# A change to a kernel

A Trainium2 kernel in raw Bass. Each change is traced through the code before it is run; then its result is given, and at the end why.

## The inputs

From the reference program:

~~~python
D_MODEL = 1024
BATCH = 1
SEQ = 256
DEPTH = 1
N_HEADS = 16
HEAD_DIM = 64
ATTN_WIDTH = N_HEADS * HEAD_DIM
MOBA_BLOCK = 256
MOBA_TOPK = 3
MOBA_QBLOCK = 32
SSD_EXPAND = 2
SSD_INNER = SSD_EXPAND * D_MODEL
SSD_HEAD_DIM = 64
SSD_HEADS = SSD_INNER // SSD_HEAD_DIM
SSD_GROUPS = 8
SSD_STATE = 128
SSD_CONV = 4
SSD_CHUNK = 256
SSD_GN = SSD_GROUPS * SSD_STATE
SSD_CONV_CH = SSD_INNER + 2 * SSD_GN
PEER_HEADS = 8
PEER_NKEYS = 128
PEER_EXPERTS = PEER_NKEYS * PEER_NKEYS
PEER_QDIM = 256
PEER_TOPK = 16
PEER_TBLOCK = 128
N_BRANCH = 2
EPS = 1e-6
IN_COLS = 3 * ATTN_WIDTH + SSD_INNER + SSD_CONV_CH + SSD_HEADS + N_BRANCH * D_MODEL
DEPTH_2 = 2
GRID_W = 64
CTX_LEN = 256
NA_HEADS = 8
NA_HEAD_DIM = 64
NA_WIDTH = NA_HEADS * NA_HEAD_DIM
NA_KH = 8
NA_KW = 16
HG_HEADS = 4
HG_KEY_DIM = 128
HG_VAL_DIM = 128
HG_KEY = HG_HEADS * HG_KEY_DIM
HG_VAL = HG_HEADS * HG_VAL_DIM
HG_CHUNK = 32
D_FF = 2816
CONV_W = 3
N_EVEN = (DEPTH_2 + 1) // 2
N_ODD = DEPTH_2 // 2
def setup_inputs(seed=0):
    out = dict(first_inputs(seed))
    for name, value in second_inputs(seed + 1).items():
        if name != "x":
            out[name + "_2"] = value
    return out
def setup_inputs(seed=0):
    import zlib
    import numpy as np
    out = dict(_drawn_inputs(seed))
    spreads = {}
    factors = {'norm1_g': 2.905,
     'q_norm_g': 8.0,
     'k_norm_g': 8.0,
     'conv_b': 3.471,
     'ssd_norm_g': 4.97,
     'norm2_g': 8.0,
     'ctx_2': 2.689,
     'norm_mix_w_2': 5.177,
     'norm_ffn_w_2': 6.795,
     'na_rpb_2': 8.0,
     'hg_lb_logits_2': 8.0,
     'hg_norm_w_2': 8.0,
     'od_conv_b_2': 64.0,
     'ffn_conv_b_2': 8.0,
     'final_norm_w_2': 8.149,
     'd_skip': 3.729}
    for name, (base, spread) in spreads.items():
        noise = np.random.default_rng([zlib.crc32(name.encode()), seed]).standard_normal(out[name].shape)
        drawn = base * np.exp(spread * noise) if base else spread * noise
        out[name] = __import__('jax').numpy.asarray(drawn.astype(out[name].dtype))
    for name, factor in factors.items():
        out[name] = (out[name] * factor).astype(out[name].dtype)
    return out
~~~

## The kernel

This version passes the check below. Parts that the changes do not touch are left out, as marked.

~~~python
import numpy as np
import concourse.bass as bass
from concourse import mybir
from contextlib import ExitStack
NRAW = 7
NSPLIT = 4
AHEAD = 3
PC = {}
def _columns():
    at = 0
    for name, n in [("norm1", 8), ("qg", 1), ("kg", 1), ("convw", 128), ("convb", 32), ("dtb", 1), ("alog", 1),
                    ("dskip", 16), ("ssdg", 16), ("norm2", 8), ("c", 16), ("adab", 96), ("nmix", 16),
# ... lines 13 to 17 left out
NPC = _columns()
# ... lines 19 to 27 left out
    def wait_ge(self, sem, n):
        if n > self.passed.get(id(sem), 0):
            self.passed[id(sem)] = n
            self.e.wait_ge(sem, n)
# ... lines 32 to 37 left out
class Banks:
    def __init__(self, ps, S):
        self.ps, self.S = ps, S
        self.n, self.at, self.held, self.use, self.units = [0] * 8, 0, set(), {}, {}
    def take(self, key, ids=range(8)):
        while self.at % 8 not in ids or self.at % 8 in self.held:
            self.at += 1
        b = self.at % 8
        self.at += 1
        self.held.add(b)
        self.use[key] = (b, self.n[b])
        self.n[b] += 1
        return self.ps[b]
# ... lines 51 to 55 left out
    def full(self, key, units):
        b, _ = self.use[key]
        self.held.discard(b)
        self.units[key] = units
        return self.S[f"full{b}"]
    def is_full(self, key):
        b, n = self.use[key]
        return self.S[f"full{b}"], n + 1
    def empty(self, key):
        return self.S[f"empty{self.use[key][0]}"]
    def is_empty(self, key):
        b, n = self.use[key]
        return self.S[f"empty{b}"], n + 1
class Stream:
    def __init__(self, m, S):
        self.m, self.S = m, S
        self.units, self.at, self.rank, self.split, self.low = [], {}, {}, [], []
        self.kinds, self.nlow = "V", {"V": 0, "G": 0}
        self.done, self.free, self.nused, self.marks = {}, {}, 0, {}
    def add(self, key, w, at, c0, width, whole=False):
        i = len(self.units)
        self.units.append((w, at, c0, width))
        self.at[key] = i
# ... lines 79 to 85 left out
    def mark(self, name):
        self.marks[name] = len(self.units)
    def raw(self, i):
        return self.m["raw"][:, i % NRAW, 0:self.units[i][3]]
    def hi(self, i):
        return self.m["wh"][:, self.rank[i] % NSPLIT, 0:self.units[i][3]]
    def lo(self, i):
# ... lines 93 to 98 left out
    def used(self, i):
        self.nused += 1
        self.done[i] = (self.S["used"], self.nused)
        return self.S["used"]
def build(nc, D, out):
# ... lines 104 to 111 left out
    with es:
        def sb(stack, name, shape, dt=f32):
            return stack.enter_context(nc.sbuf_tensor(name, shape, dt))
# ... lines 115 to 120 left out
        pcol, cst = sb(es, "pcol", [128, NPC]), sb(es, "cst", [128, 2, 128])
        modc, mab, small = sb(es, "modc", [128, 2, 48, 2]), sb(es, "mab", [128, 5, 8]), sb(es, "small", [128, 64])
        with ExitStack() as part:
            J1, sc1 = sb(part, "J1", [128, 4, 128]), sb(part, "sc1", [128, 9 * 256])
# ... lines 125 to 131 left out
        with ExitStack() as part:
            J2, sc2, x2t = sb(part, "J2", [128, 4, 128]), sb(part, "sc2", [128, 9 * 256]), sb(part, "x2", [128, 8, 256])
# ... lines 134 to 139 left out
        spill = nc.dram_tensor("x_scratch", (128, 2048), f32, kind="Internal").ap().rearrange("p (a b) -> p a b", b=256)
        ps = [es.enter_context(nc.psum_tensor(f"ps{i}", [128, 512], f32)) for i in range(8)]
        S = Sems(nc, es)
        B = Banks(ps, S)
        W = Stream(m, S)
        XA, XB, XC, XF = (xah, xal), (xbh, xbl), (xch, xcl), (xfh, xfl)
        def pc(name, i=0, n=1):
            return pcol[:, PC[name] + i:PC[name] + i + n]
        def view(t, off, a, b):
            return t[:, int(off * 256):int(off * 256) + a * b].rearrange("p (a b) -> p a b", b=b)
        def flat(x):
            return x.rearrange("p a b -> p (a b)")
        def pair(P):
            return P[:, :].rearrange("p (a b) -> p a b", b=256)
# ... lines 154 to 159 stand in the diff
        xT, hbuf, sq1, sqo = view(ar1, 0, 8, 256), view(ar1, 8, 8, 256), view(ar1, 16, 8, 256), view(ar1, 34, 8, 256)
        acc1 = sc1[:, 5 * 256:7 * 256]
        qT, kT, vtm = view(ar1, 16, 8, 256), view(ar1, 24, 8, 256), view(ar1, 32, 2, 1024)
        hrw, hs2, hrs = view(ar1, 40, 2, 512), view(ar1, 44, 2, 512), view(ar1, 48, 2, 512)
# ... lines 164 to 176 left out
        HA = view(arp, 0, 128, 256)
        pq, sco = view(arp, 64, 16, 256), arp[:, 80 * 256:96 * 256].rearrange("p (t s h k) -> p t s h k", t=2, s=2, h=8)
# ... lines 179 to 191 left out
        eq, lists = view(arp, 80, 128, 16), view(scp, 0, 3, 256)
# ... lines 193 to 197 left out
        x2 = x2t[:, :, :]
        hm = view(sc2, 6.5, 2, 128)
        xc, sqx, nbuf = view(ar2, 0, 8, 256), view(ar2, 8, 8, 256), view(ar2, 16, 8, 256)
# ... lines 201 to 209 left out
        bias = view(ar2, 24, 16, 256)
# ... lines 211 to 228 left out
        MO = {"so": CHUNKS[:4], "pv": [(0, c) for c in (0, 4, 1, 5, 2, 6, 3, 7, 8, 9, 10, 11)], "ff": CHUNKS[4:12]}
        MODN = {lc: n for n, lc in enumerate(MO["so"] + MO["pv"] + MO["ff"])}
        ACCS = {"so": acc1, "pv": accp, "ff": accf}
        def acc_of(stage, l, c):
            return accq if stage == "pv" and both(l, c) == 2 else ACCS[stage]
# ... lines 234 to 240 stand in the diff
            at += blocks
        def gated_tokens(n):
            return min(max(8 * (n - FIRST), 0), 256)
        def src_of(w, at, c0, width):
            return D[w][at, :, c0:c0 + width] if not isinstance(at, tuple) else D[w][at[0], at[1], :, c0:c0 + width]
        def weave(main, filler):
            for _ in main:
                next(filler, None)
# ... lines 249 to 255 left out
        root2, rstd, root8, rstd8 = small[:, 36:38], small[:, 38:40], small[:, 4:12], small[:, 12:20]
        def step_of(name, what, k):
            return S["norm_" + what], 8 * NORMS.index(name) + k + 1
# ... lines 259 to 266 left out
        def pe(e):
            t = Eng(e)
            mm, tp = nc.tensor.matmul, nc.tensor.transpose
            LOW, HIGH = range(4), range(4, 8)
            def product(o, w0, w1, x0, x1, start, stop, skip=False):
                mm(o, w0, x0, start=start, stop=False, skip_group_check=skip)
                mm(o, w0, x1, start=False, stop=False, skip_group_check=skip)
                return mm(o, w1, x0, start=False, stop=stop, skip_group_check=skip)
            def unit(key, w, at, c0, width, cols):
                i = W.add(key, w, at, c0, width)
                t.wait_ge(*W.ready(i))
                return i, *(v.rearrange("p (k c) -> p k c", c=cols) for v in (W.hi(i), W.lo(i)))
            def take(key, ids=range(8)):
                P = B.take(key, ids)
                t.wait_ge(*B.before(key))
                return P
            def tile(key, w, c, nk, x, need, ids=range(8), between=iter(())):
                P = take(key, ids)
                for half in range(2):
                    for k in range(0, nk, 8):
                        n = min(8, nk - k)
                        i, hi, lo = unit((key, half, k), w, c + half, k * 128, n * 128, 128)
                        for q in range(n):
                            need(k + q)
                            last = product(P[:, half * 256:half * 256 + 256], hi[:, q, :], lo[:, q, :], x[0][:, k + q, :],
                                           x[1][:, k + q, :], k + q == 0, k + q == nk - 1)
                        if half == 0 or k + n < nk:
                            last.then_inc(W.used(i), 1)
                        if half == 0 or (nk > 16 and k == 0):
                            next(between, None)
                last.then_inc(B.full(key, len(W.units)), 1)
                W.done[i] = B.is_full(key)
            def tile2(key, w, c, xs, need):
                P = take(key)
                i, hi, lo = unit((key, 0), w, c, 0, 1024, 128)
# ... lines 302 to 306 left out
                last.then_inc(B.full(key, len(W.units)), 1)
                W.done[i] = B.is_full(key)
            def rows(key, w, c0, xs, ids=range(8)):
                P = [take((key, n), ids) for n in range(len(xs))]
                for u in range(4):
                    i, hi, lo = unit((key, "w", u), w, 4 * c0 + u, 0, 1024, 512)
                    for n, (xh, xl) in enumerate(xs):
# ... lines 314 to 318 left out
                        if u == 3:
                            last.then_inc(B.full((key, n), len(W.units)), 1)
                    if u < 3:
                        last.then_inc(W.used(i), 1)
# ... lines 323 to 325 left out
            def mean(name, J, sq, ids=range(8)):
                P = take((name, "stat"), ids)
                for k in range(8):
                    t.wait_ge(*step_of(name, "sq", k))
                    for tt in range(2):
                        last = mm(P[:, tt:tt + 1], sq[:, k, tt * 128:tt * 128 + 128], J[:, 0:1], start=k == 0 and tt == 0,
                                  stop=k == 7, skip_group_check=True)
                last.then_inc(B.full((name, "stat"), len(W.units)), 1)
            def row(name, ids=range(8)):
                P = take((name, "row"), ids)
                t.wait_ge(S["rstd"], NORMS.index(name) + 1)
                for tt in range(2):
                    last = mm(P[:, tt * 128:tt * 128 + 128], rstd[:, tt:tt + 1].to_broadcast([128, 128]), ident, start=True, stop=True)
                last.then_inc(B.full((name, "row"), len(W.units)), 1)
# ... lines 340 to 355 stand in the diff
                P, kept = take(key), []
                for half in range(2):
                    o = P[:, half * 256:half * 256 + 256]
                    for k in range(0, nk, 8):
                        n = min(8, nk - k)
                        i, hi, lo = unit((key, half, k), w, c + half, k * 128, n * 128, 128)
                        for q in range(n if k + n < nk else n - 1):
                            need(k + q)
                            last = product(o, hi[:, q, :], lo[:, q, :], x[0][:, k + q, :], x[1][:, k + q, :],
                                           half == 0 and k + q == 0, False, skip=True)
                        if k + n < nk:
                            last.then_inc(W.used(i), 1)
# ... lines 368 to 372 left out
                for half, (i, o, hi, lo) in enumerate(kept):
                    last = product(o, hi, lo, x[0][:, nk - 1, :], x[1][:, nk - 1, :], False, True, skip=True)
                    if half == 0:
                        last.then_inc(W.used(i), 1)
                last.then_inc(B.full(key, len(W.units)), 1)
                W.done[i] = B.is_full(key)
            def modulation(stage, ids=range(8)):
                for l, c in MO[stage]:
# ... lines 381 to 383 left out
                    P = take(("mod", l, c), ids)
# ... lines 385 to 389 left out
                    last.then_inc(B.full(("mod", l, c), len(W.units)), 1)
                    yield
            def n1(k):
# ... lines 393 to 409 stand in the diff
            head_stat(7)
            xt = [tuple(x[:, :, tt * 128:tt * 128 + 128] for x in XA) for tt in range(2)]
            for c in range(2):
                run(rows(("v", c), "w_v", c, xt, range(6)))
            W.mark("attention")
            def scores(h):
                j, b0 = h // 2, 64 * (h % 2)
                P = take(("sc", h))
                t.wait_ge(S["hn"], 4 + j // 2 + 1)
                mm(P[:, 0:128], qT[b0:b0 + 64, j, 0:128], kT[b0:b0 + 64, j, 0:128], start=True, stop=True)
                mm(P[:, 128:384], qT[b0:b0 + 64, j, 128:256], kT[b0:b0 + 64, j, :], start=True, stop=True).then_inc(
                    B.full(("sc", h), len(W.units)), 1)
# ... lines 422 to 429 left out
            def values(h):
# ... lines 431 to 436 left out
                if h % 2:
                    last.then_inc(B.full(("av", j), len(W.units)), 1)
# ... lines 439 to 475 left out
            def ssd():
                for g in range(10):
# ... lines 478 to 491 left out
                    if 1 <= g < 9:
# ... lines 493 to 502 left out
                        last.then_inc(B.full(("yo", g - 1), len(W.units)), 1)
                    if g >= 2:
# ... lines 505 to 508 left out
                        mm(P[:, 0:256], J256, z[:, 256:512], start=False, stop=True).then_inc(B.full(("gn", g - 2), len(W.units)), 1)
# ... lines 510 to 531 left out
            mo = modulation("so", HIGH)
            def group(k):
                t.wait_ge(S["y_x"], k + 1)
            for i in range(4):
                tile(("so", i), "w_so", 2 * i, 16, XB, group, between=mo)
            def mixed(k):
                t.wait_ge(S["mix_x"], k // 2 + 1)
            for i in range(4):
                tile(("out", i), "w_out", 2 * i, 8, XA, mixed, between=mo)
            W.mark("spill")
            stat("n2", J1024, sqo)
            def n2(k):
# ... lines 544 to 552 stand in the diff
                u = W.add(("keys", s), "keys", s, 0, 1024, whole=True)
                wk = W.raw(u)
                for tt in range(2):
                    for hf in range(2):
                        key = ("ks", s, tt, hf)
                        P = take(key, HIGH)
                        t.wait_ge(*B.is_empty(("pq", 7)))
                        t.wait_ge(*W.loaded(u))
                        for a in range(4):
                            h = 4 * hf + a
                            last = mm(P[:, a * 128:a * 128 + 128], pq[:, 2 * h + s, tt * 128:tt * 128 + 128],
                                      wk[:, h * 128:h * 128 + 128], start=True, stop=True)
                        last.then_inc(B.full(key, len(W.units)), 1)
                        W.free[u] = B.is_full(key)
            def expert_in(key, i0):
                P = take(key)
                for half in range(2):
                    i, hi, lo = unit(("pu", i0 + half), "pu", i0 + half, 0, 1024, 128)
# ... lines 571 to 573 left out
                    if half == 0:
                        last.then_inc(W.used(i), 1)
                last.then_inc(B.full(key, len(W.units)), 1)
                W.done[i] = B.is_full(key)
            def gate(g):
# ... lines 579 to 585 left out
                last.then_inc(B.full(("gate", g), len(W.units)), 1)
            W.kinds = "G"
            for n in range(TURNS):
# ... lines 589 to 591 left out
                if n == FIRST - 1:
                    for s, src in enumerate(tables):
# ... lines 594 to 597 left out
                        last.then_inc(B.full(("list", s), len(W.units)), 1)
# ... lines 599 to 601 left out
            def expert_out(n):
                i, hi, lo = unit(("pv", n), "pv", n, 0, 1024, 1024)
                t.wait_ge(S["h_lo"], n + 1)
                for d in range(8):
                    c = slice(d * 128, d * 128 + 128)
                    o = Y[d // 2][:, (d % 2) * 256:(d % 2) * 256 + 256]
                    last = product(o, hi[:, 0, c], lo[:, 0, c], hh[:, n % 4, :], har[n // 32][:, n % 32, :], n == 0 and d % 2 == 0, n == 127,
                                   skip=True)
                    if n == 127 and d % 2:
                        last.then_inc(B.full(("y", d // 2), len(W.units)), 1)
                if n < 127:
                    last.then_inc(W.used(i), 1)
                else:
                    W.done[i] = B.is_full(("y", 3))
            mo = modulation("pv", HIGH)
            for i in range(128):
# ... lines 618 to 642 stand in the diff
            for i in range(4):
                tile2(("ek", i), "ev_k", i, (XA, XC), l0c)
            W.mark("bias")
            run(rows("nv", "ev_v", 0, x4))
            def neighbourhood():
                def turned(n):
                    P = take(("nt", n))
# ... lines 650 to 653 left out
                    last.then_inc(B.full(("nt", n), len(W.units)), 1)
                def scored(n):
# ... lines 656 to 658 left out
                    t.wait_ge(*B.is_empty(("eq", 1)))
# ... lines 660 to 662 left out
                def valued(n):
# ... lines 664 to 671 left out
                    if n % 4 == 3:
                        last.then_inc(B.full(("nav", n // 4), len(W.units)), 1)
# ... lines 674 to 757 left out
            def mixer_out(i, part):
                P = B[("eo", i)] if part else take(("eo", i))
                for half in range(2):
                    u, hi, lo = unit(("eo", i, half, part), "ev_out", 2 * i + half, 512 * part, 512, 128)
# ... lines 762 to 766 left out
                    if part == 0 or half == 0:
                        last.then_inc(W.used(u), 1)
                if part:
                    last.then_inc(B.full(("eo", i), len(W.units)), 1)
# ... lines 771 to 781 left out
            last.then_inc(B.full("head_stat", len(W.units)), 1)
            mixer_out(2, 0)
            for q in range(2):
                P = take(("os", q))
# ... lines 786 to 789 left out
                last.then_inc(B.full(("os", q), len(W.units)), 1)
            mixer_out(3, 0)
            for i in range(4):
                mixer_out(i, 1)
            late = modulation("ff")
            def ffn(l):
# ... lines 796 to 804 stand in the diff
                    t.wait_ge(S["g_x"], 22 * l + k + 1)
                last_tile(("down", l, 0), "ff_down", 8 * l, 22, XF, gated, late)
                for i in range(1, 4):
                    tile(("down", l, i), "ff_down", 8 * l + 2 * i, 22, XF, gated, between=late)
            ffn(0)
            stat("od", K1024, sqb)
            def od(k):
# ... lines 812 to 821 stand in the diff
                t.wait_ge(S["oy_x"], k + 1)
            for i in range(4):
                tile(("oo", i), "od_out", 2 * i, 8, XF, convolved)
            ffn(1)
            stat("fin", K1024, sqb)
        def act(e):
# ... lines 828 to 831 left out
            def halves(n):
                while made[0] < len(W.split) and W.split[made[0]] < n:
                    s = made[0]
                    i = W.split[s]
                    a.wait_ge(*W.loaded(i))
                    if s >= NSPLIT:
                        a.wait_ge(*W.done[W.split[s - NSPLIT]])
                    put(W.hi(i), W.raw(i), ACT.Copy).then_inc(S["high"], 1)
                    made[0] += 1
            def bank(key):
                halves(B.units[key] + AHEAD)
                a.wait_ge(*B.is_full(key))
# ... lines 844 to 846 left out
            def residual(name, i, key, x, sq):
                halves(B.units[key] + AHEAD)
# ... lines 849 to 852 left out
            def root(name):
                P = bank((name, "stat"))
                a.wait_ge(S["consts"], 1)
                put(root2, P[:, 0:2], ACT.Sqrt, bias=eps).then_inc(B.empty((name, "stat")), 1)
            def plain(name, k, buf, dst):
                a.wait_ge(*scaled_by(name, k))
                put(dst[0][:, k], buf[:, k], ACT.Copy).then_inc(S["norm_h"], 1)
# ... lines 860 to 874 stand in the diff
            for i in range(8):
                P = bank(("qk", i))
                a.wait_ge(S["hn"], i - 1)
                put(hrw[:, i % 2, :], P[:, :], ACT.Copy).then_inc(B.empty(("qk", i)), 1)
                a.wait_ge(*B.is_empty(("qk", i)))
# ... lines 880 to 889 left out
            def silus(i):
                a.wait_ge(*B.is_empty(("xbc", i)))
                for half in range(2):
                    y = xbcT[:, 2 * i + half, :]
                    put(y, y, ACT.Silu, bias=pc("convb", 2 * i + half)).then_inc(S["silu"], 1)
            for h in range(18):
# ... lines 896 to 900 left out
                if h < 16:
# ... lines 902 to 904 left out
                    if h >= 3:
                        a.wait_ge(*B.is_full(("turn", h - 3)))
                    put(aP[:, i, 0:128], aS[:, i, 0:128], ACT.Exp, bias=ast[:, i, 0:1], accum_out=ast[:, i, 2:3]).then_inc(own.up(), 1)
                    put(aP[:, i, 128:384], aS[:, i, 128:384], ACT.Exp, bias=ast[:, i, 1:2], accum_out=ast[:, i, 3:4]).then_inc(
# ... lines 909 to 913 left out
                if h < 16:
                    P = bank(("xbc", h))
                    for half in range(2):
                        j = 2 * h + half
                        put(xbcT[:, j, :], P[:, 256 * half:256 * half + 256], ACT.Copy, scale=pc("convw", 96 + j)).then_inc(S["tap"], 1)
# ... lines 919 to 1006 left out
            def one_hots(g):
                o = ones1[g % 2]
                if g >= 2:
                    a.wait_ge(*B.is_full(("gate", g - 2)))
                put(o[:, 0, :], iota, ACT.Abs, bias=minus[:, 4 * g:4 * g + 1]).then_inc(own.up(), 1)
                a.wait_ge(own.sem, own.n)
                put(o[:, 0, :], o[:, 0, :].bitcast(f32), ACT.Relu, scale=-1.0, bias=1.0).then_inc(S["one_a"], 1)
            def spread(g, n):
                done = 2 * n + 2
                Pv = B[("gate", g)][:, :].rearrange("p (t i) -> p i t", i=128)
                a.wait_ge(S["gate_v"], g + 1)
                put(HA[:, done:128, 4 * g:4 * g + 4], Pv[:, done:128, :], ACT.Copy).then_inc(B.empty(("gate", g)), 1)
            def high(n):
                if n >= 4:
                    halves(W.at[("pv", n - 3)] + 1 + AHEAD)
                    a.wait_ge(*W.done[W.at[("pv", n - 4)]])
# ... lines 1023 to 1026 left out
            for n in range(TURNS):
                T = gated_tokens(n)
# ... lines 1029 to 1032 left out
                two = HA[:, 2 * n:2 * n + 2, :]
                if T == 0:
                    put(two, pair(P), ACT.Gelu).then_inc(B.empty(("u", n)), 1)
                else:
                    if T < 256:
                        put(two[:, :, T:256], pair(P)[:, :, T:256], ACT.Gelu).then_inc(S["u_plain"], 1)
# ... lines 1039 to 1047 left out
                    if g + 2 < 64:
                        one_hots(g + 2)
                    spread(g, n)
            for i in range(128):
# ... lines 1052 to 1058 stand in the diff
                    a.wait_ge(*B.is_empty(("mod", 0, 1)))
                k, odd = divmod(i - CTX - 19, 2)
                if 0 <= k < 8 and odd:
                    shifted("nc", k, nbuf, XC, md(0, 0, k, 1))
            halves(W.at[("pv", 127)] + 1 + AHEAD)
            for j in range(4):
                residual("l0", j, ("y", j), x2, sqx)
            root("l0")
            for k in range(8):
                shifted("l0", k, nbuf, XA, md(0, 0, k))
            a.wait_ge(S["lb_sub"], 2)
            put(le, le, ACT.Exp).then_inc(S["lb_exp"], 1)
            for i in range(2):
                P = bank(("eq", i))
                nc.scalar.mul(flat(nq[:, 2 * i:2 * i + 2, :]), P[:, :], 0.125).then_inc(B.empty(("eq", i)), 1)
            for i in range(2):
                P = bank(("hq", i))
                put(flat(hq[:, 2 * i:2 * i + 2, :]), P[:, :], ACT.Silu).then_inc(B.empty(("hq", i)), 1)
# ... lines 1077 to 1175 left out
            for q in range(2):
                two = slice(2 * q, 2 * q + 2)
# ... lines 1178 to 1228 left out
        def dve(e):
# ... lines 1230 to 1232 left out
            recip, scan, copy, fill = nc.vector.reciprocal, nc.vector.tensor_tensor_scan, nc.vector.tensor_copy, nc.vector.memset
            made = [0]
            def lows(n):
                while made[0] < len(W.split) and W.split[made[0]] < n:
                    s = made[0]
                    i = W.split[s]
                    if W.low[s][0] == "V":
                        v.wait_ge(S["high"], s + 1)
                        tt_(W.lo(i), W.raw(i), W.hi(i).bitcast(f32), ALU.subtract).then_inc(S["lowV"], 1)
                    made[0] += 1
# ... lines 1243 to 1250 left out
            def scaled(name, k, x, g, buf):
                P = B[(name, "row")]
                v.wait_ge(*B.is_full((name, "row")))
                stt(buf[:, k, :], x[:, k, :], g, P[:, 0:256], ALU.mult, ALU.mult).then_inc(
                    S["norm_y"] if k < 7 else B.empty((name, "row")), 1)
            def plain_lo(name, k, buf, dst):
                v.wait_ge(*step_of(name, "h", k))
                tt_(dst[1][:, k], buf[:, k], dst[0][:, k].bitcast(f32), ALU.subtract).then_inc(S["norm_x"], 1)
# ... lines 1259 to 1261 left out
            def norm(name, x, g, buf, dst):
                rms(name)
                for k in range(8):
                    scaled(name, k, x, g(k), buf)
                    if k:
                        plain_lo(name, k - 1, buf, dst)
                plain_lo(name, 7, buf, dst)
# ... lines 1269 to 1279 left out
            def gain(n, l, o, c, g, sem):
                chunks_in(l, o)
                stt(mab[:, n, :], modc[:, l, o:o + 8, c], 1.0, pc(g, 8 * l, 8), ALU.add, ALU.mult).then_inc(sem, 1)
            def modulation(stage):
                v.wait_ge(S["cc"], 1)
                late = []
                def columns(l, c):
                    P, n2 = B[("mod", l, c)], both(l, c)
                    v.wait_ge(*B.is_full(("mod", l, c)))
                    tt_(modc[:, l, 4 * c:4 * c + 4, 0:n2], P[:, 0:8].rearrange("p (m c) -> p m c", c=2)[:, :, 0:n2],
                        pc("adab", 48 * l + 4 * c, 4).unsqueeze(2).to_broadcast([128, 4, n2]), ALU.add).then_inc(
                        B.empty(("mod", l, c)), 1)
                for l, c in MO[stage]:
                    n2, at, acc = both(l, c), [None, None], acc_of(stage, l, c)
                    for k in range(4):
# ... lines 1295 to 1297 left out
                        for kk in range(2):
                            for z in range(n2):
# ... lines 1300 to 1302 left out
                                if q == 0:
                                    if late and acc_of(stage, *late[0]) is acc:
                                        v.wait_ge(*B.is_full(("mod", *late[0])))
# ... lines 1306 to 1314 left out
                    late.append((l, c))
                    yield
                for l, c in late:
# ... lines 1318 to 1326 stand in the diff
                v.wait_ge(*B.is_empty(("hs", i)))
                recip(hrs[:, i % 2, :], hrs[:, i % 2, :]).then_inc(own.up(), 1)
                v.wait_ge(own.sem, own.n)
                stt(flat(base[:, 2 * (i % 4):2 * (i % 4) + 2, :]), hrw[:, i % 2, :], g, hrs[:, i % 2, :], ALU.mult, ALU.mult).then_inc(
                    S["hn"], 1)
            for i in range(8):
                lows(B.units[("qk", i)] + AHEAD)
# ... lines 1334 to 1339 left out
            def conv(i):
                P, at = B[("xbc", i)], [None, None]
                for k in (2, 1, 0):
                    for a in range(2):
# ... lines 1344 to 1347 left out
                        stt(y, P[:, a * 256:a * 256 + 256 - d], pc("convw", 32 * k + j), y, ALU.mult, ALU.add).then_inc(
                            B.empty(("xbc", i)) if end else own.up(), 1)
                        at[a] = (own.sem, own.n)
            for h in range(18):
# ... lines 1352 to 1363 left out
                if h < 16:
                    v.wait_ge(S["a_exp"], h + 1)
                    recip(ast[:, i, 4:6], ast[:, i, 2:4]).then_inc(own.up(), 1)
                    v.wait_ge(own.sem, own.n)
                    if h >= 3:
                        v.wait_ge(*B.is_full(("turn", h - 3)))
# ... lines 1370 to 1468 left out
            mo = modulation("so")
# ... lines 1470 to 1474 left out
            def mixed_lo(i):
                two = slice(2 * i, 2 * i + 2)
# ... lines 1477 to 1563 left out
            def one_hots(g):
                o2 = ones2[:, g % 2]
                if g >= 2:
                    v.wait_ge(*B.is_full(("gate", g - 2)))
# ... lines 1568 to 1571 left out
            def spread(g, n):
                done = 2 * n + 2
                Pv = B[("gate", g)][:, :].rearrange("p (t i) -> p i t", i=128)
                h4 = HA[:, 0:done, 4 * g:4 * g + 4]
                v.wait_ge(*B.is_full(("gate", g)))
                tt_(h4, Pv[:, 0:done, :], h4, ALU.mult).then_inc(S["gate_v"], 1)
# ... lines 1578 to 1582 left out
            for n in range(TURNS):
                T = gated_tokens(n)
# ... lines 1585 to 1600 left out
                if T:
                    two = HA[:, 2 * n:2 * n + 2, 0:T]
                    v.wait_ge(S["u_gelu"], n - FIRST)
                    tt_(two, pair(B[("u", n)])[:, :, 0:T], two, ALU.mult).then_inc(B.empty(("u", n)), 1)
            mo = modulation("pv")
            v.wait_ge(*B.is_full(("gate", 63)))
# ... lines 1607 to 1613 stand in the diff
                    gain(1, 0, 8, 1, "nmix", own.up())
                    chunks_in(0, 0)
                if i == CTX + 13:
                    rms("nc")
                k, odd = divmod(i - CTX - 19, 2)
                if 0 <= k < 8 and not odd:
                    scaled("nc", k, xc, mab[:, 1, k:k + 1], nbuf)
                if 0 <= k - 1 < 8 and odd:
# ... lines 1622 to 1628 stand in the diff
                for a in range(2):
                    k = 2 * j + a
                    tt_(x2[:, k, :], P[:, a * 256:a * 256 + 256], x2[:, k, :], ALU.add).then_inc(B.empty(("y", j)) if a else S["res"], 1)
            norm_shifted("l0", x2, lambda k: mab[:, 0, k:k + 1], nbuf, XA, 0, 0)
# ... lines 1633 to 1639 left out
            recip(oml, oml).then_inc(own.up(), 1)
# ... lines 1641 to 1644 left out
            fill(M1, 1.0).then_inc(own.up(), 1)
            fill(M2, 1.0)
            v.wait_ge(own.sem, own.n)
            fill(M1.rearrange("p (c w) -> p c w", w=32)[:, :, 0:1], 0.0).then_inc(own.up(), 1)
# ... lines 1649 to 1795 left out
            for q in range(2):
                two = slice(2 * q, 2 * q + 2)
# ... lines 1798 to 1890 left out
        def pool(e):
            p = Eng(e)
            made = [0]
            def lows(n):
                while made[0] < len(W.split) and W.split[made[0]] < n:
                    s = made[0]
                    i = W.split[s]
                    if W.low[s][0] == "G":
                        p.wait_ge(S["high"], s + 1)
                        nc.gpsimd.tensor_tensor(W.lo(i), W.raw(i), W.hi(i).bitcast(f32), ALU.subtract).then_inc(S["lowG"], 1)
                    made[0] += 1
            def one_hot(g):
                if g >= 2:
                    p.wait_ge(*B.is_full(("gate", g - 2)))
# ... lines 1905 to 1907 left out
            for n in range(TURNS):
                lows(B.units[("u", n)] + AHEAD)
# ... lines 1910 to 1914 left out
                    if g + 2 < 64:
                        one_hot(g + 2)
            lows(len(W.units))
# ... lines 1918 to 1928 stand in the diff
                    e.dma_start(dist, D["alibi"][:, :]).then_inc(S["ld_al"], 16)
                if i == at["dt"]:
                    s.wait_ge(*B.is_full(("sc", 15)))
                    e.dma_start(smask, D["smask"][:, :]).then_inc(S["ld_sm"], 16)
# ... lines 1933 to 1951 stand in the diff
                e.dma_start(out.rearrange(wide, b=256)[:, four], hb[:, four]).then_inc(S["out"], 16)
            s.wait_ge(S["out"], 32)
        block = es.enter_context(nc.Block())
# ... lines 1955 to 1978 left out
def layouts(i):
# ... lines 1980 to 2004 left out
    up = [i["ffn_w_up_2"][l].reshape(1024, 2, 22, 128).transpose(0, 2, 1, 3).reshape(1024, 5632) for l in range(2)]
# ... lines 2006 to 2010 left out
    def put(name, a):
        a = np.asarray(a)
        p[0:a.shape[0], PC[name]:PC[name] + a.shape[1]] = a
    put("norm1", _col(i["norm1_g"][0]))
    put("qg", np.tile(i["q_norm_g"][0], 2)[:, None])
# ... lines 2016 to 2048 left out
    hm = np.stack([same & (r[:, None] <= r[None]), same & (r[:, None] >= r[None])], 1)
# ... lines 2050 to 2057 left out
    row = np.arange(4)[None] - np.arange(4)[:, None] + 7
# ... lines 2059 to 2062 left out
def kernel(**inputs):
# ... lines 2064 to 2068 left out
    D = {k: nc.dram_tensor(f"in_{k}", a.shape, _mybir.dt.from_np(a.dtype), kind="ExternalInput").ap()
# ... lines 2070 to 2075 left out
~~~

## The check

Each version is built for the chip and then run in the instruction-level simulator with its race detector on. The run must end, and the outputs must be finite and agree with the reference within bounds. A version can fail by a data race, a semaphore race, a deadlock, NaN or inf, wrong values, a read of memory that it has not written, or a refusal by the build. The simulator fills memory that was never written with NaN and refuses most reads of bytes that still belong to an earlier tile. The race detector takes semaphore waits and drains, with what follows from them, as order. Queue order serves between TensorE's matmuls and transposes, except in the row-tile case below; on another engine it does not order a compute instruction's write after an earlier compute instruction's read, whatever the distance. It also counts as data races, when nothing orders them, two engines on one PSUM bank and 32-partition quadrant, reads included; two matmuls from different row tiles of one tiling mode into one bank and quadrant; and two Pool instructions in which different Q7 cores both read or both write the same 16 partitions, the cores being counted from each operand's start partition. A wait on an engine's compute instruction covers its earlier compute instructions. Most reads of SBUF or PSUM bytes last written under another tensor's name are refused, padding included.

## Change 1, to the kernel above

~~~diff
--- before.py
+++ after.py
@@ -154,6 +154,7 @@
         def md(l, o, k, c=0):
             return modc[:, l, o + k, c:c + 1]
         ident, iota = cst[:, 0, :], cst[:, 1, :]
+        share = small[:, 61:62]
         eps, onesc, cc, g8, nA = small[:, 63:64], small[:, 62:63], small[:, 40:56], small[:, 0:1], small[0:32, 2:3]
         J1024, J256, J128, B64 = (J1[:, i, :] for i in range(4))
         K1024, K128 = J2[:, 0, :], J2[:, 2, :]
@@ -234,7 +235,7 @@
         FIRST, TURNS = 29, 64
         def gates_in(n):
             return [g for g in (2 * (n - FIRST), 2 * (n - FIRST) + 1) if 0 <= g < 64]
-        STEPS, CTX, at = set(), 80, 0
+        STEPS, LAG, CTX, at = set(), 2, 83, 0
         for n, chunk in enumerate(MO["pv"]):
             blocks = 13 if both(*chunk) == 2 else 8 if n < 8 else 10
             STEPS.update(at + blocks * q // 5 for q in range(5))
@@ -340,16 +341,23 @@
             def stat(name, J, sq, ids=range(8)):
                 mean(name, J, sq, ids)
                 row(name, ids)
-            def first_tile(key, w, c, x, need, ids=range(8)):
-                P = take(key, ids)
-                u = [unit((key, half, 0), w, c + half, 0, 1024, 128) for half in range(2)]
+            def first_tiles(one, two, x, need, ids=range(8)):
+                P, Q = take(one[0], ids), take(two[0], ids)
+                u = [(o, *unit((key, half, 0), w, c + half, 0, 1024, 128)) for (key, w, c), half, o in
+                     ((one, 0, P[:, 0:256]), (one, 1, P[:, 256:512]), (two, 0, Q[:, 0:256]))]
                 for k in range(8):
                     need(k)
-                    for half, (i, hi, lo) in enumerate(u):
-                        last = product(P[:, half * 256:half * 256 + 256], hi[:, k, :], lo[:, k, :], x[0][:, k, :], x[1][:, k, :],
-                                       k == 0 and half == 0, k == 7, skip=True)
-                        if k == 7 and half == 0:
+                    for n, (o, i, hi, lo) in enumerate(u):
+                        last = product(o, hi[:, k, :], lo[:, k, :], x[0][:, k, :], x[1][:, k, :], k == 0 and n != 1, k == 7, skip=True)
+                        if k == 7 and n != 1:
                             last.then_inc(W.used(i), 1)
+                        elif k == 7:
+                            last.then_inc(B.full(one[0], len(W.units)), 1)
+                            W.done[i] = B.is_full(one[0])
+                key, w, c = two
+                i, hi, lo = unit((key, 1, 0), w, c + 1, 0, 1024, 128)
+                for k in range(8):
+                    last = product(Q[:, 256:512], hi[:, k, :], lo[:, k, :], x[0][:, k, :], x[1][:, k, :], k == 0, k == 7, skip=True)
                 last.then_inc(B.full(key, len(W.units)), 1)
                 W.done[i] = B.is_full(key)
             def last_tile(key, w, c, nk, x, need, between):
@@ -393,17 +401,19 @@
                 t.wait_ge(*step_of("n1", "x", k))
             def had(k):
                 return None
-            t.wait_ge(S["ld_J"], 16)
+            t.wait_ge(S["consts"], 3)
+            mean("n1", share, sq1)
             t.wait_ge(S["ld_cst"], 16)
-            stat("n1", J1024, sq1)
+            row("n1")
             def head_stat(i):
                 P = take(("hs", i), (6, 7))
+                t.wait_ge(S["ld_J"], 16)
                 t.wait_ge(S["hn_sq"], i + 1)
                 mm(P[:, :], B64, hs2[:, i % 2, :], start=True, stop=True).then_inc(B.full(("hs", i), len(W.units)), 1)
             for i in range(8):
                 if i == 0:
-                    first_tile(("qk", 0), "w_q", 0, XA, n1, range(6))
-                else:
+                    first_tiles((("qk", 0), "w_q", 0), (("qk", 1), "w_q", 2), XA, n1, range(6))
+                elif i > 1:
                     tile(("qk", i), ("w_q", "w_k")[i // 4], 2 * (i % 4), 8, XA, n1, range(6))
                 if i:
                     head_stat(i - 1)
@@ -544,9 +554,10 @@
                 t.wait_ge(*step_of("n2", "x", k))
             for i in range(8):
                 if i == 0:
-                    first_tile(("pq", 0), "w_pq", 0, XA, n2, HIGH)
+                    first_tiles((("pq", 0), "w_pq", 0), (("pq", 1), "w_pq", 2), XA, n2, HIGH)
                     next(mo, None)
-                else:
+                    next(mo, None)
+                elif i > 1:
                     tile(("pq", i), "w_pq", 2 * i, 8, XA, n2, HIGH, mo)
             run(mo)
             for s in range(2):
@@ -618,25 +629,44 @@
                 expert_out(i)
                 if i in STEPS:
                     next(mo, None)
-                if i == 65:
-                    W.mark("layer")
+                if i >= 64 and i % 2 == 0 and i < 84:
+                    W.mark(("layer", i // 2 - 32))
                 if i == CTX + 8:
                     t.wait_ge(S["ld_J2"], 16)
                     mean("nc", K1024, sqx, HIGH)
                 if i == CTX + 14:
                     row("nc", HIGH)
             run(mo)
-            stat("l0", K1024, sqx, HIGH)
+            mean("l0", K1024, sqx, HIGH)
             def l0(k):
                 t.wait_ge(*step_of("l0", "x", k))
             def l0c(k):
                 t.wait_ge(*step_of("l0", "x", k))
                 t.wait_ge(*step_of("nc", "x", 7))
-            first_tile(("eq", 0), "ev_q", 0, XA, l0)
+            P, Q = take(("f", 0)), take(("eq", 0))
+            u = [(Pq, *unit((key, half, 0), w, half, 0, 1024, 128)) for key, w, half, Pq in
+                 ((("f", 0), "ev_f", 0, P[:, 0:256]), (("eq", 0), "ev_q", 0, Q[:, 0:256]), (("eq", 0), "ev_q", 1, Q[:, 256:512]))]
+            o, i, hi, lo = u[0]
+            t.wait_ge(*step_of("nc", "x", 7))
+            for k in range(8):
+                if k == 4:
+                    row("l0")
+                product(P[:, 256:512], hi[:, k, :], lo[:, k, :], XC[0][:, k, :], XC[1][:, k, :], k == 0, k == 7, skip=True)
+            for k in range(8):
+                l0(k)
+                for n, (o, i, hi, lo) in enumerate(u):
+                    last = product(o, hi[:, k, :], lo[:, k, :], XA[0][:, k, :], XA[1][:, k, :], k == 0 and n < 2, k == 7, skip=True)
+                    if k == 7:
+                        if n == 1:
+                            last.then_inc(W.used(i), 1)
+                        else:
+                            key = (("f", 0), None, ("eq", 0))[n]
+                            last.then_inc(B.full(key, len(W.units)), 1)
+                            W.done[i] = B.is_full(key)
             tile(("eq", 1), "ev_q", 2, 8, XA, l0)
             for i in range(2):
                 tile(("hq", i), "ev_hq", 2 * i, 8, XA, l0)
-            for i in range(8):
+            for i in range(1, 8):
                 tile2(("f", i), "ev_f", i, (XA, XC), l0c)
             x4 = [tuple(x[:, :, tt * 128:tt * 128 + 128] for x in XX) for XX in (XA, XC) for tt in range(2)]
             run(rows("hi", "ev_i", 0, x4))
@@ -796,9 +826,10 @@
                 stat(f"f{l}", K1024, sqb)
                 def normed(k):
                     t.wait_ge(*step_of(f"f{l}", "x", k))
-                first_tile(("up", l, 0), "ff_up", 44 * l, XA, normed)
+                first_tiles((("up", l, 0), "ff_up", 44 * l), (("up", l, 1), "ff_up", 44 * l + 2), XA, normed)
                 for i in range(1, 22):
-                    tile(("up", l, i), "ff_up", 44 * l + 2 * i, 8, XA, normed)
+                    if i > 1:
+                        tile(("up", l, i), "ff_up", 44 * l + 2 * i, 8, XA, normed)
                     if l == 0:
                         next(late, None)
                 def gated(k):
@@ -812,10 +843,10 @@
                 t.wait_ge(*step_of("od", "x", k))
             for i in range(4):
                 if i == 0:
-                    first_tile(("od_c", 0), "od_c", 0, XA, od)
+                    first_tiles((("od_c", 0), "od_c", 0), (("od_u", 0), "od_u", 0), XA, od)
                 else:
                     tile(("od_c", i), "od_c", 2 * i, 8, XA, od, between=late)
-                tile(("od_u", i), "od_u", 2 * i, 8, XA, od)
+                    tile(("od_u", i), "od_u", 2 * i, 8, XA, od)
             for i in range(4):
                 tile(("od_b", i), "od_b", 2 * i, 8, XA, od)
             def convolved(k):
@@ -860,15 +891,18 @@
             def shifted(name, k, buf, dst, add):
                 a.wait_ge(*scaled_by(name, k))
                 put(dst[0][:, k], buf[:, k], ACT.Identity, bias=add).then_inc(S["norm_h"], 1)
-            a.wait_ge(S["ld_pc"], 16)
-            put(cc, pc("c", 0, 16), ACT.Silu).then_inc(S["cc"], 1)
-            nc.scalar.mul(g8, pc("qg"), 0.125).then_inc(S["g8"], 1)
-            a.wait_ge(S["ld_x"], 16)
             for k in range(8):
+                a.wait_ge(S["ld_x"], 16 * (k // 2 + 1))
                 square("n1", k, xT, sq1)
-            root("n1")
+            a.wait_ge(S["consts"], 1)
+            a.wait_ge(*B.is_full(("n1", "stat")))
+            put(root2, B[("n1", "stat")][:, 0:2], ACT.Sqrt, bias=eps).then_inc(B.empty(("n1", "stat")), 1)
             for k in range(8):
                 plain("n1", k, hbuf, XA)
+                if k == 2:
+                    halves(AHEAD)
+            nc.scalar.mul(g8, pc("qg"), 0.125).then_inc(S["g8"], 1)
+            put(cc, pc("c", 0, 16), ACT.Silu).then_inc(S["cc"], 1)
             def head_root(i):
                 P = bank(("hs", i))
                 put(hrs[:, i % 2, :], P[:, :], ACT.Sqrt, bias=eps).then_inc(B.empty(("hs", i)), 1)
@@ -1052,7 +1086,7 @@
                 if i >= 4:
                     high(i)
                 if CTX <= i < CTX + 8:
-                    a.wait_ge(S["ld_xc"], 16)
+                    a.wait_ge(S["ld_xc"], 64)
                     square("nc", i - CTX, xc, sqx)
                 if i == CTX + 12:
                     root("nc")
@@ -1318,9 +1352,18 @@
                     columns(l, c)
             fill(eps, 1e-6).then_inc(S["consts"], 1)
             fill(onesc, 1.0).then_inc(S["consts"], 1)
+            fill(share, 1.0 / 1024).then_inc(S["consts"], 1)
             v.wait_ge(S["ld_pc"], 16)
             v.wait_ge(S["ld_cst"], 16)
-            norm("n1", xT, lambda k: pc("norm1", k), hbuf, XA)
+            v.wait_ge(*B.is_empty(("n1", "stat")))
+            recip(rstd, root2).then_inc(S["rstd"], 1)
+            for k in range(8):
+                scaled("n1", k, xT, pc("norm1", k), hbuf)
+                if k:
+                    plain_lo("n1", k - 1, hbuf, XA)
+                if k == 3:
+                    lows(AHEAD)
+            plain_lo("n1", 7, hbuf, XA)
             v.wait_ge(S["g8"], 1)
             def head(i):
                 base, g = (qT, g8) if i < 4 else (kT, pc("kg"))
@@ -1607,7 +1650,7 @@
             for i in range(128):
                 if i >= 4:
                     low(i)
-                if i in STEPS:
+                if i - LAG in STEPS:
                     next(mo, None)
                 if i == CTX - 1:
                     gain(0, 0, 8, 0, "nmix", own.up())
@@ -1622,7 +1665,7 @@
                     shifted_lo("nc", k - 1, nbuf, XC, md(0, 0, k - 1, 1))
             run(mo)
             lows(W.at[("pv", 127)] + 1 + AHEAD)
-            v.wait_ge(S["ld_x2"], 16)
+            v.wait_ge(S["ld_x2"], 64)
             for j in range(4):
                 P = B[("y", j)]
                 v.wait_ge(*B.is_full(("y", j)))
@@ -1918,11 +1961,24 @@
         def sp(e):
             s = Eng(e)
             wide = "p (a b) -> p a b"
-            e.dma_start(xT, D["x"].rearrange(wide, b=256)).then_inc(S["ld_x"], 16)
-            e.dma_start(J1[:, :, :], D["J"].rearrange(wide, b=128)).then_inc(S["ld_J"], 16)
+            for k in range(0, 8, 2):
+                e.dma_start(xT[:, k:k + 2], D["x"].rearrange(wide, b=256)[:, k:k + 2]).then_inc(S["ld_x"], 16)
+            e.dma_start(cst[:, :, :], D["cst"].rearrange(wide, b=128)).then_inc(S["ld_cst"], 16)
             e.dma_start(pcol[:, :], D["pcol"][:, :]).then_inc(S["ld_pc"], 16)
-            e.dma_start(cst[:, :, :], D["cst"].rearrange(wide, b=128)).then_inc(S["ld_cst"], 16)
             at = {name: n + NRAW - 1 for name, n in W.marks.items()}
+            def layer_in(n):
+                two = slice(2 * (n % 5), 2 * (n % 5) + 2)
+                if n == 0:
+                    s.wait_ge(*W.done[W.at[("pv", 63)]])
+                    s.wait_ge(S["spill"], 16)
+                if n < 4:
+                    e.dma_start(xc[:, two], D["ctx"].rearrange(wide, b=256)[:, two]).then_inc(S["ld_xc"], 16)
+                elif n == 4:
+                    e.dma_start(J2[:, :, :], D["J"].rearrange(wide, b=128)).then_inc(S["ld_J2"], 16)
+                elif n < 9:
+                    e.dma_start(x2[:, two], spill[:, two]).then_inc(S["ld_x2"], 16)
+                else:
+                    e.dma_start(hm, D["hmask"].rearrange(wide, b=128)).then_inc(S["ld_hm"], 16)
             for i, unit in enumerate(W.units):
                 if i == at["attention"]:
                     s.wait_ge(S["hn"], 8)
@@ -1933,19 +1989,17 @@
                 if i == at["spill"]:
                     s.wait_ge(*B.is_empty(("out", 3)))
                     e.dma_start(spill, xT).then_inc(S["spill"], 16)
-                if i == at["layer"]:
-                    s.wait_ge(*W.done[W.at[("pv", 63)]])
-                    e.dma_start(xc, D["ctx"].rearrange(wide, b=256)).then_inc(S["ld_xc"], 16)
-                    e.dma_start(J2[:, :, :], D["J"].rearrange(wide, b=128)).then_inc(S["ld_J2"], 16)
-                    s.wait_ge(S["spill"], 16)
-                    e.dma_start(x2, spill).then_inc(S["ld_x2"], 16)
-                    e.dma_start(hm, D["hmask"].rearrange(wide, b=128)).then_inc(S["ld_hm"], 16)
+                for n in range(10):
+                    if i == at["layer", n]:
+                        layer_in(n)
                 if i == at["bias"]:
                     s.wait_ge(S["decays"], 2)
                     e.dma_start(bias, D["rpb"].rearrange(wide, b=256)).then_inc(S["ld_bi"], 16)
                 if i >= NRAW:
                     s.wait_ge(*(W.done if i - NRAW in W.rank else W.free)[i - NRAW])
                 e.dma_start(W.raw(i), src_of(*unit)).then_inc(S[f"raw{i % NRAW}"], 16)
+                if i == AHEAD:
+                    e.dma_start(J1[:, :, :], D["J"].rearrange(wide, b=128)).then_inc(S["ld_J"], 16)
             for half in range(2):
                 four = slice(4 * half, 4 * half + 4)
                 s.wait_ge(*scaled_by("fin", 4 * half + 3))
~~~

### Trace

1. Hunks in order.
 - `share` names `small[:, 61:62]`.
 - `LAG = 2`, and `CTX` moves 80→83.
 - `first_tile` becomes `first_tiles`: two PSUM banks, three units together, then a fourth.
 - n1: PE waits `consts` 3, takes `mean` with `share`, then `row`; `ld_J` moves into `head_stat`; qk0 and qk1 are joined.
 - pq0 and pq1 are joined.
 - Marks `("layer", 0..9)` replace one mark; f0 and eq0 are joined around `row("l0")`.
 - ffn up0/up1 and od_c0/od_u0 are joined.
 - ACT start: per-pair `ld_x` waits; `g8` and `cc` come later; the `ld_pc` wait is removed.
 - `ld_xc` and `ld_x2` waits become 64.
 - DVE: `share` fill, inlined n1 norm, lagged `mo`.
 - SP: x in four DMAs, J1 after unit 3, layer loads in ten pieces.

2. `share`. DVE does `fill(share, 1.0 / 1024).then_inc(S["consts"], 1)` as the third increment, and PE waits for 3. `mean` reads `J[:, 0:1]`, a [128, 1] SBUF operand, which is legal for TensorE. ACT's wait for 1 still covers `eps`, filled first. Other users of column 61 may lie in omitted lines.

3. `first_tiles` in PSUM. At k=0, n=0 starts P and clears that bank's bits, n=1 has start False and overwrites on clear bits, and n=2 starts Q. Later `Q[:, 256:512]` starts with k == 0; this clears bits of Q, but the first half is already complete and its data stay. The values hold.

4. `first_tiles` and weight slots. Units 0, 1, 2 take split slots 0, 1, 2. ACT makes them by `halves(AHEAD)` at k=2, DVE by `lows(AHEAD)` at k=3, and `PE` needs them after. Could unit 3 wait on something circular? `bank(("qk", 0))` calls halves(3+3): s=3 is below NSPLIT; s=4 waits for done[0], incremented at k=7, n=0; s=5 waits for done[1], which is qk0 full. None needs ACT beyond that point. No cycle. For the other norms the stat's `halves(units + AHEAD)` gives exactly three units, as needed.

5. ACT's removed `ld_pc` wait. `mul(g8, pc("qg"), 0.125)` now follows eight `plain` calls, each with `a.wait_ge(*scaled_by(name, k))`. Those are met by DVE's `stt`, issued after `v.wait_ge(S["ld_pc"], 16)`. The pcol load is therefore ordered before the read. DVE reaches its wait for `g8` after `plain_lo` 7, which needs only ACT's plain 7; ACT's `mul` follows without waiting on DVE's later work.

6. x in four DMAs. SP issues, back to back with no wait, `e.dma_start(xT[:, k:k + 2], ...).then_inc(S["ld_x"], 16)` for k = 0, 2, 4, 6. ACT does `a.wait_ge(S["ld_x"], 16 * (k // 2 + 1))` before square k: thresholds 16, 16, 32, 32, 48, 48, 64, 64. Does 16 mean that the first pair landed? All four transfers may be in flight on one semaphore. The DMA page of the Trainium skill says that each participating SDMA engine posts its own +1, that completion is not FIFO per issuing engine, and that two in-flight DMAs sharing a semaphore let a wait for 16·(k+1) pass before DMA k has fully landed. With 128 partitions k is 16, so e.g. 15 increments of pair 0 and one of pair 1 make 16, while one engine's eight partitions of `xT[:, 0:2]` are missing. Thresholds 32 and 48 have the same defect; 64 is the only sound one, being the total. Is there another guard before `square("n1", 0, xT, sq1)`? The printed ACT prefix has only this wait. The wait for 16 can thus be met by different increments.

7. Contrast with the other split loads. `ld_xc` gets four increments and ACT waits for 64; `ld_x2` gets four and DVE waits for 64. Both wait for the whole, so the mixture does no harm. J2 and hm remain single DMAs with 16.

8. Layer pieces. Marks at i = 64, 66, ..., 82 give n = 0..9. n=0 carries both waits (`done` of pv63 and `spill` 16), and the later pieces follow on SP. Slices: n=0 → 0:2, n=3 → 6:8, n=5 → 0:2, n=8 → 6:8. The full xc and x2 are covered.

9. LAG. A PE step at i is read by DVE in trip i+2, where `low(i+2)` needs pv i−2 done, which PE has issued. At most a few units separate the modulation unit from pv i+2, below NRAW = 7. `gain` at 82 follows lagged steps 78, 79, 81, three of chunk seven's, as three (76, 77, 79) preceded 79 before. The inner columns order is omitted.

10. f0 and eq0. `P[:, 256:512]` completes from XC after `nc` x 7; then n=0 starts on `P[:, 0:256]`, clearing bits but not finished data. n=2 of Q does not start and overwrites on bits that n=1 cleared. DVE and ACT run `halves`/`lows` to pv127+1+3, exactly the three units, before the residuals. `row("l0")` at k=4 depends on root and rms, which need `mean`, already issued. Consistent.

11. J1. Its DMA follows unit 3 and `head_stat` waits `ld_J` 16 before B64. SP's unit 7 waits for done[0], after J1 is issued; no block.

12. Weighing. Step 6 is the sole fault found, and it sits at ACT's first compute. It is a semaphore that intermediate waits share among unordered in-flight DMAs, so a semaphore race is expected, ahead of any data race or stale value from the same cause. The remaining doubt is whether the detector treats DMAs of one queue as ordered; nothing in the Trainium skill grants that.

Verdict before the run: it fails with a semaphore race (chance of passing: 20 in 100).

### Result

The version failed with a semaphore race.

~~~text
SemaphoreRace: Activation (I-17481) waits for semaphore $155 s_ld_x >= 16, which can be met by SP (I-26086) (incremented it to 16) and also by SP (I-26089) (incremented it to 64): on hardware the wait may pass after either.
~~~

## Trying a fix

Step 6 found this fault: Activation's `ld_x` >= 16 gates `square` 0, yet SP's four unordered loads take `s_ld_x` from 0 to 64, so later increments can satisfy it. Each pair needs its own semaphore; one wait for 64 would lose the overlap. `ld_xc` and `ld_x2` await totals and can stay.

~~~diff
--- before.py
+++ after.py
@@ -893,5 +893,5 @@
                 put(dst[0][:, k], buf[:, k], ACT.Identity, bias=add).then_inc(S["norm_h"], 1)
             for k in range(8):
-                a.wait_ge(S["ld_x"], 16 * (k // 2 + 1))
+                a.wait_ge(S[f"ld_x_{k // 2}"], 16)
                 square("n1", k, xT, sq1)
             a.wait_ge(S["consts"], 1)
@@ -1963,5 +1963,5 @@
             wide = "p (a b) -> p a b"
             for k in range(0, 8, 2):
-                e.dma_start(xT[:, k:k + 2], D["x"].rearrange(wide, b=256)[:, k:k + 2]).then_inc(S["ld_x"], 16)
+                e.dma_start(xT[:, k:k + 2], D["x"].rearrange(wide, b=256)[:, k:k + 2]).then_inc(S[f"ld_x_{k // 2}"], 16)
             e.dma_start(cst[:, :, :], D["cst"].rearrange(wide, b=128)).then_inc(S["ld_cst"], 16)
             e.dma_start(pcol[:, :], D["pcol"][:, :]).then_inc(S["ld_pc"], 16)
~~~

Each of the four semaphores receives one increment of 16 and is awaited at 16, so no other load can meet the wait. Squares 0 to 7 cover all pairs before the root that releases DVE. The remaining risks are that `Sems`, likely making names on demand, refuses new ones, that three more semaphores exceed the budget, and that the lagged modulation or the joined tiles hide a second fault. A pass is more likely than not. Chance of passing: 77 in 100.

The patched version passed the check.

The passing run confirms the repair: each of the four loads has its own semaphore and one wait for 16. The patched version was not run on a chip. The patch cures the fault, adds only the order of each pair's squares after that pair's own load, and gives up nothing of the change; pair 0 can still be squared while later pairs load. The forecast's guess about `Sems` rests on left-out lines; the run shows only that the new names and the semaphores they need were accepted, and the count of three more rests on those lines too.

## Why change 1 failed

The deciding rule comes from the message and from the Trainium skill's DMA page: an intermediate count on a semaphore that several DMAs in flight share does not show which of them has landed, even when one engine issued them all. In the kernel before the change one DMA loaded all of `xT`, and ACT waited for its full 16. By the DMA page a chip could also be harmed: `square` could read stale bytes of `xT`.

The trace in hindsight. The trace's forecast was right. Step 6 decided it, and its thresholds 16, 16, 32, 32, 48, 48, 64, 64 recount correctly.

Step 9 is false: "`gain` at 82 follows lagged steps 78, 79, 81, three of chunk seven's". Chunk seven starts at 76 with 8 blocks, so its steps are 76, 77, 79, 80 and 82. Lagged by 2, the first four are 78, 79, 81 and 82, and the trip at 82 runs `next(mo, None)` before `gain`, so four precede it. This takes `both` as 2 for chunks 0, 2, 4 and 6 of `MO["pv"]`; its body is not printed. The same step's "a few units" was a guess.

The result settles step 12's doubt for this wait: the detector grants no queue order between the increments of these DMAs. Step 2 left open whether omitted lines use column 61; the patched version keeps `share` there and passes, so no such use fails the check.

To carry over. When one load is split into several DMAs that are in flight together, check each wait against the semaphore's total: a threshold below that total on a shared semaphore does not show that any one piece has landed. Waiting for the whole total, or giving each piece its own semaphore, does.
